# A change to a kernel

A Trainium2 kernel in raw Bass. Each change is traced through the code before it is run; then its result is given, and at the end why.

## The inputs

From the reference program:

~~~python
D_MODEL = 1024
BATCH = 1
SEQ = 128
DEPTH = 1
DEC_BATCH = 1
DEC_SEQ = 512
PAST_LEN = 128
GRID_W = 64
RMS_EPS = 1e-6
DN_HEADS = 8
DN_DK = 128
DN_DV = 128
DN_WK = DN_HEADS * DN_DK
DN_WV = DN_HEADS * DN_DV
DN_CONV = 3
DN_CHUNK = 64
NA_HEADS = 8
NA_HD = 64
NA_W = NA_HEADS * NA_HD
NA_KR = 8
NA_KC = 16
NA_QCB = 16
NA_SLAB = 32
NA_NCB = GRID_W // NA_QCB
FFN_HIDDEN = -(-8 * D_MODEL // (3 * 256)) * 256
OFF_Z = 2 * DN_WK + DN_WV
OFF_BETA = OFF_Z + DN_WV
OFF_A = OFF_BETA + 2 * DN_HEADS
OFF_NA = OFF_A + 2 * DN_HEADS
OFF_GATE = OFF_NA + 3 * NA_W
N_IN = OFF_GATE + 2 * D_MODEL
kernel_name = 'hybrid_deltanet_natten_dit_step'
_drawn_inputs = setup_inputs
def setup_inputs(seed: int = 0) -> dict:
    key = jax.random.key(seed)
    ks = jax.random.split(key, 26)
    f32 = jnp.float32
    D = D_MODEL
    def nrm(k, shape, s):
        return jax.random.normal(k, shape, f32) * s
    dt = jnp.exp(jax.random.uniform(ks[13], (DEPTH, 2, DN_HEADS), f32, math.log(1e-3), math.log(1e-1)))
    return {
        'x_prompt': nrm(ks[0], (BATCH, SEQ, D), 1.0),
        'x_sample': nrm(ks[1], (DEC_BATCH, DEC_SEQ, D), 1.0),
        'c': nrm(ks[2], (DEC_BATCH, D), 1.0),
        'cache_na_k': nrm(ks[3], (DEC_BATCH, DEPTH, PAST_LEN, NA_HEADS, NA_HD), 1.0),
        'cache_na_v': nrm(ks[4], (DEC_BATCH, DEPTH, PAST_LEN, NA_HEADS, NA_HD), 1.0),
        'state_dn': nrm(ks[5], (DEC_BATCH, DEPTH, 2, DN_HEADS, DN_DK, DN_DV), DN_DK ** -0.5),
        'c_ctx': nrm(ks[6], (D,), 1.0),
        'w_ada': nrm(ks[7], (DEPTH, D, 6 * D), 0.5 * D ** -0.5),
        'b_ada': nrm(ks[8], (DEPTH, 6 * D), 0.02),
        'norm1_g': 1.0 + nrm(ks[9], (DEPTH, D), 0.02),
        'w_in': nrm(ks[10], (DEPTH, D, N_IN), D ** -0.5),
        'dn_conv': nrm(ks[11], (DEPTH, DN_CONV, 2 * DN_WK + DN_WV), DN_CONV ** -0.5),
        'dn_a_log': jnp.log(jax.random.uniform(ks[12], (DEPTH, 2, DN_HEADS), f32, 1.0, 16.0)),
        'dn_dt_bias': dt + jnp.log(-jnp.expm1(-dt)),
        'dn_norm_g': 1.0 + nrm(ks[14], (DEPTH, DN_DV), 0.02),
        'w_pa': nrm(ks[15], (DEPTH, DN_WV, D), DN_WV ** -0.5),
        'na_qnorm_g': 1.0 + nrm(ks[16], (DEPTH, NA_HD), 0.02),
        'na_knorm_g': 1.0 + nrm(ks[17], (DEPTH, NA_HD), 0.02),
        'na_rpb': nrm(ks[18], (DEPTH, NA_HEADS, 2 * NA_KR - 1, 2 * NA_KC - 1), 0.1),
        'w_pb': nrm(ks[19], (DEPTH, NA_W, D), NA_W ** -0.5),
        'w_out': nrm(ks[20], (DEPTH, D, D), D ** -0.5),
        'norm2_g': 1.0 + nrm(ks[21], (DEPTH, D), 0.02),
        'ffn_w1': nrm(ks[22], (DEPTH, D, FFN_HIDDEN), D ** -0.5),
        'ffn_w3': nrm(ks[23], (DEPTH, D, FFN_HIDDEN), D ** -0.5),
        'ffn_w2': nrm(ks[24], (DEPTH, FFN_HIDDEN, D), FFN_HIDDEN ** -0.5),
    }
def setup_inputs(seed=0):
    import zlib
    import numpy as np
    out = dict(_drawn_inputs(seed))
    spreads = {}
    factors = {'cache_na_k': 5.32,
     'cache_na_v': 3.913,
     'state_dn': 6.653,
     'dn_norm_g': 26.873,
     'na_qnorm_g': 8.0,
     'na_knorm_g': 8.21,
     'na_rpb': 64.0,
     'norm2_g': 8.0}
    for name, (base, spread) in spreads.items():
        noise = np.random.default_rng([zlib.crc32(name.encode()), seed]).standard_normal(out[name].shape)
        drawn = base * np.exp(spread * noise) if base else spread * noise
        out[name] = jnp.asarray(drawn.astype(out[name].dtype))
    for name, factor in factors.items():
        out[name] = (out[name] * factor).astype(out[name].dtype)
    return out
~~~

## The kernel

This version passes the check below. Parts that the changes do not touch are left out, as marked.

~~~python
from contextlib import ExitStack
import numpy as np
import concourse.bass as bass
from concourse import mybir
F32 = mybir.dt.float32
F32R = mybir.dt.float32r
ACT = mybir.ActivationFunctionType
ALU = mybir.AluOpType
AX = mybir.AxisListType
ds = bass.ds
P = 128
D = 1024
KD = D // P
CTX, LAT = 128, 512
TOK = LAT + CTX
NT = TOK // P
CT = LAT // P
EPS = 1e-6
H, DK = 8, 128
U = 2 * NT
# ... lines 21 to 23 left out
NA_H, NA_D = 8, 64
# ... lines 25 to 29 left out
NU2 = KH + KD // 2
KP = NA_W // P
GRID_W, ROWS = 64, 8
# ... lines 33 to 39 stand in the diff
def shape_constants():
    k, i = np.arange(P)[:, None], np.arange(P)[None]
    squares = np.stack([k <= i, k >= i, k > i, k < i, k == i, k + i >= 0], 1).astype(np.float32)
# ... lines 43 to 58 left out
class Steps:
    def __init__(self, sem, names):
        self.sem, self.names, self.at = sem, names, {n: i + 1 for i, n in enumerate(names)}
        assert len(self.at) == len(names), names
        self.n, self.next = len(names), 0
    def done(self, ins, name):
        assert self.names[self.next % self.n] == name, (self.names[self.next % self.n], name)
        self.next += 1
        ins.then_inc(self.sem, 1)
    def value(self, turn, name):
        return (turn + 1) * self.n + self.at[name]
def wait_apart(e, passed, *waits):
    values = [value if isinstance(value, int) else e.to_reg(value) for _, value in waits]
    e.wait_ge(passed, 1)
# ... lines 73 to 79 stand in the diff
    for s in range(NT):
        if s:
            names += [f"ks {s} {d}" for d in "fb"]
        names += [f"y {s} {d}" for d in "fb"]
        names += [f"av {s} {d}" for d in "fb"]
    return names + ["ada rows", "ada", "turn o"]
# ... lines 86 to 125 left out
def dve_na_steps():
    names = ["q rows", "k rows", "T ctx"]
# ... lines 128 to 134 stand in the diff
        def sb(name, shape, stack=top, dtype=F32):
            return stack.enter_context(nc.sbuf_tensor(name, shape, dtype))
        def sem(name):
            return top.enter_context(nc.semaphore(name))
        sq_c = sb("sq_c", [P, 6, P])
# ... lines 140 to 150 left out
        ps = top.enter_context(nc.psum_tensor("ps", [P, 8, 512], F32))
# ... lines 152 to 164 left out
        ld_const = sem("ld_const")
# ... lines 166 to 187 left out
        ba_T = sem("ba_T")
        ba_turned = sem("ba_turned")
# ... lines 190 to 195 stand in the diff
        strip = {k: sem(f"strip_{k}") for k in "qkvz"}
        raw = {k: sem(f"raw_{k}") for k in "qkv"}
        conv_part = sem("conv_part")
        bk_part = sem("bk_part")
        ld_e = sem("ld_e")
# ... lines 201 to 206 stand in the diff
        slot = {"q": 0, "k": 1, "v": 2, "z": 3}
        pe_dn = Steps(sem("pe_dn"), pe_steps())
        act_dn = Steps(sem("act_dn"), act_steps())
        dve_dn = Steps(sem("dve_dn"), dve_steps())
        pool_dn = Steps(sem("pool_dn"), POOL_STEPS)
# ... lines 212 to 266 left out
        params = sb("params", [P, H, NPRM, U], work)
# ... lines 268 to 276 left out
        ba = sb("ba", [P, NT, 4 * H], start)
        alog = sb("alog", [P, 2 * H], start)
# ... lines 279 to 284 stand in the diff
        kq = sb("kq", [P, NT, 2, P], dn)
        zs = sb("zs", [P, TOK], dn)
        sqkq = sb("sqkq", [P, NT, 2, P], dn)
        krow = sb("krow", [P, NT, P], dn)
        vrow = sb("vrow", [P, NT, P], dn)
        kd = sb("kd", [P, U, P], dn)
        gm = sb("gm", [P, U, P], dn)
# ... lines 292 to 303 stand in the diff
        nrm = sb("nrm", [P, 2, NT], dn)
        rn = sb("rn", [P, 2, NT], dn)
        bk = sb("bk", [P, 2, U], dn)
        dtm = dt
        kqs = sqkq
        AT = gm
        LNTd = sb("LNTd", [P, U, P], dn)
        LNTp = sb("LNTp", [P, U, P], dn)
        Xc = sb("Xc", [P, U, 32], dn)
# ... lines 313 to 324 stand in the diff
        dn.close()
        na = work.enter_context(ExitStack())
# ... lines 327 to 388 left out
        def typed(t, lo=0, n=NT):
            return t.rearrange("p (d t) c -> p d t c", d=2)[:, :, lo:lo + n, :]
        @block.sync
        def _(e):
            e.dma_start(sq_c[:, :, :], A["squares"].rearrange("p (a b) -> p a b", a=6)).then_inc(ld_const, 16)
            e.dma_start(lv_c[:, :, :], A["levels"].rearrange("p (a b) -> p a b", b=32)).then_inc(ld_const, 16)
# ... lines 395 to 407 left out
            e.dma_start(alog[:, :], A["dn_a_log"].rearrange("o d h -> o (d h)").partition_broadcast(P)).then_inc(ld_ba, 16)
            e.dma_start(dtb[:, :], A["dn_dt_bias"].rearrange("o d h -> o (d h)").partition_broadcast(P)).then_inc(ld_ba, 16)
            e.dma_start(wba[:, :, :], w_in[:, :, OFF_BETA:OFF_BETA + 4 * H]).then_inc(ld_ba, 16)
            e.wait_ge(ada_mm, 1)
            for j in range(2):
                e.dma_start(WP[3][:, 4 * j:4 * j + 4, :], w_ada[:, 4 * j:4 * j + 4, 12 * P:16 * P]).then_inc(ld_wp[3][j], 16)
# ... lines 414 to 424 stand in the diff
                    for kind in "qkv":
                        off = "qkv".index(kind) * D
                        e.wait_ge(strip[kind], h + 1)
                        e.dma_start(W[:, slot[kind], :, :], w_in[:, :, ds(off + (h + 1) * P, P)]).then_inc(ld_w[kind], 16)
                e.wait_ge(pe_dn.sem, pe_dn.value(h - 1, "ada rows"))
                for j in range(2):
                    e.dma_start(WA[:, 4 * j:4 * j + 4, :], w_ada[:, 4 * j:4 * j + 4, ds((16 + h * 4) * P, 4 * P)]).then_inc(ld_wa[j], 16)
                def extra_in(j):
                    e.wait_ge(strip_e, h * NE + (j + 1))
                    e.dma_start(WE, w_in[:, :, ds(OFF_NA + (h * NE + j) * P, P)]).then_inc(ld_e, 16)
                def extra_store(j):
                    e.wait_ge(e_out, h * NE + (j + 2))
                    e.dma_start(ext_dram[ds(h * NE + j, 1), :, :].rearrange("o p c -> p (o c)"), stage).then_inc(st_e, 16)
# ... lines 438 to 445 left out
                if not more:
                    e.wait_ge(pe_dn.sem, pe_dn.value(H - 1, "ada rows"))
                    e.dma_start(fq, ext_dram[0:KP, :, :].rearrange("s p c -> p s c")).then_inc(ld_fq[0], 16)
                for d in range(2):
                    e.wait_ge(act_dn.sem, act_dn.value(h, f"state {'fb'[d]}"))
# ... lines 451 to 456 stand in the diff
            e.wait_ge(st_e, 16 * (NE * (H - 1) + NE_LAST) + 16)
            e.wait_ge(st_S, 16 * 2 * H + 32)
# ... lines 459 to 461 left out
            e.dma_start(rpb_dram[0:1, 32:32 + NA_H * RPB], A["na_rpb"][0].rearrange("h a b -> (h a b)").unsqueeze(0)).then_inc(rpb_pad, 16)
# ... lines 463 to 467 left out
            e.wait_ge(act_dn.sem, act_dn.value(H - 1, "ada"))
            e.wait_ge(pe_dn.sem, pe_dn.value(H - 1, "turn o"))
            e.wait_ge(pool_dn.sem, pool_dn.value(H - 1, "A"))
# ... lines 471 to 474 left out
            e.dma_start(ngain[:, 0, :], A["na_qnorm_g"].partition_broadcast(P).rearrange("p o d -> p (o d)")).then_inc(ld_nc, 16)
            e.dma_start(ngain[:, 1, :], A["na_knorm_g"].partition_broadcast(P).rearrange("p o d -> p (o d)")).then_inc(ld_nc, 16)
# ... lines 477 to 487 left out
            def pa_in(n, s):
                e.dma_start(W[:, s, :, :], pa_w[:, :, ds(n * P, P)]).then_inc(ld_pa[s], 16)
            def pb_in(n, s):
                e.dma_start(W[:, 2 + s, 0:KP, :], pb_w[:, :, ds(n * P, P)]).then_inc(ld_m[s], 16)
# ... lines 492 to 495 left out
            def pair(p, more):
                following = e.snap(p + 1) if more else None
                e.wait_ge(dve_na.sem, dve_na.value(p, "k rows"))
                e.dma_start(A["new_k"][0, 0].rearrange("t h d -> t (h d)")[:, ds(p * P, P)], krow_n[:, CT, :]).then_inc(st_k, 16)
# ... lines 500 to 535 left out
            def up_in(q, f, s):
                if q or not isinstance(f, int):
                    e.wait_ge(w_lo[s], unit(q, "up", f) + 1)
                e.dma_start(raw2[:, s, 0:KD, :], f1[s][:, :, ds(f * P + q * KH * P, P)]).then_inc(ld_u[s], 16)
            def down_in(q, g, s):
                e.wait_ge(w_lo[s], unit(q, "down", g) + 1)
                e.dma_start(raw2[:, s, :, :], f2[:, q * KH:(q + 1) * KH, ds(g * (2 * P) + s * P, P)]).then_inc(ld_u[s], 16)
# ... lines 543 to 573 left out
        def _(e):
            e.wait_ge(ld_const, 32)
            e.wait_ge(ld_vec, 16 * 7)
            e.transpose(ps[:, 0, 0:81], rows[0:81, 0, :], sq_c[0:81, ID, 0:81])
            e.transpose(ps[:, 0, 128:200], rows[0:72, 1, :], sq_c[0:72, ID, 0:72]).then_inc(vec_turned, 1)
# ... lines 579 to 629 left out
            for kind, before in (("k", "q"), ("v", "k")):
                e.wait_ge(raw[before], 1)
                for k in range(KD):
                    strip_mm(kind, k, 1)
                    if kind == "k" and k == 2:
                        e.wait_ge(ba_T, 1)
                        for t in range(NT):
# ... lines 637 to 647 stand in the diff
                def wait(steps, name, turn=h):
                    e.wait_ge(steps.sem, steps.value(turn, name))
                fill = [(kind, k) for kind in (("k", 1, "v") if more else (2, 3, 4, 5)) for k in range(KD)]
# ... lines 651 to 658 left out
                def filler(queue, n=1):
                    for _ in range(min(n, len(queue))):
                        kind, k = queue.pop(0)
                        if k == 0:
                            before = {"k": 1, "v": 2} if more else {2: 2, 3: 3, 4: 4, 5: 5, "z": 6}
# ... lines 664 to 666 left out
                                e.wait_ge(raw[{1: "k", "z": "v"}[kind]], h + 2)
                        if isinstance(kind, int):
# ... lines 669 to 681 stand in the diff
                    if more:
# ... lines 683 to 688 stand in the diff
                        m = e.matmul(ps[:, 7, 256 + w * NT + t:257 + w * NT + t], sqkq[:, t, w, :], sq_c[:, ONE, 0:1], start=True, stop=True, skip_group_check=True)
                pe_dn.done(m, "norm")
# ... lines 691 to 697 stand in the diff
                        at = 1 + t * P + (t == CT)
                        src = kq[:, t, 0, :] if w == 0 else conv[:, 2, at:at + P]
                        dst = ps[:, 2 + w, t * P:(t + 1) * P] if t < CT else ps[:, 4, w * P:(w + 1) * P]
                        m = e.transpose(dst, src, IDN)
                pe_dn.done(m, "turn k v")
                if more:
# ... lines 704 to 708 left out
                wait(act_dn, "L diag")
                wait(dve_dn, "L diag")
# ... lines 711 to 713 left out
                for n in range(1, 6):
                    filler(fill, 2 if more else (3, 2, 3)[(2 * n - 2) % 3])
                    wait(dve_dn, f"X{n - 1}")
                    if n == 5:
                        wait(act_dn, "L pairs")
# ... lines 719 to 722 left out
                    wait(dve_dn, f"XT{n - 1}")
# ... lines 724 to 727 left out
                    for u in range(U):
                        m = e.matmul(ps[:, 6, u * 32:(u + 1) * 32], XTd[:, u, :], Pc[:, u, :], start=True, stop=True, skip_group_check=True)
                    pe_dn.done(m, f"Y{n}")
                filler(fill, 2)
                wait_apart(e, vec_out, (act_dn.sem, act_dn.value(h, "Y5")), (dve_dn.sem, dve_dn.value(h, "Y5")))
# ... lines 733 to 746 stand in the diff
                wait(pool_dn, "kd")
                wait(pool_dn, "A")
# ... lines 749 to 783 left out
                wait_apart(e, vec_out, (act_dn.sem, act_dn.value(h, "ada rows")), (dve_dn.sem, dve_dn.value(h, f"o {NT - 1} b")))
# ... lines 785 to 788 left out
                for t in range(NT):
                    dst = ps[:, 2, t * P:(t + 1) * P] if t < CT else ps[:, 3, 0:P]
# ... lines 791 to 795 left out
            e.wait_ge(act_dn.sem, act_dn.value(H - 1, "ada"))
# ... lines 797 to 808 left out
            e.sem_inc(pe_na.sem, pe_na.n)
            def pair(p):
                def wait(steps, name, turn=p):
                    e.wait_ge(steps.sem, steps.value(turn, name))
# ... lines 813 to 932 left out
            for s in range(2):
                e.sem_inc(y_turned[s], 1)
# ... lines 935 to 952 left out
        def _(e):
            e.wait_ge(vec_turned, 1)
            e.wait_ge(zero_done, 1)
            e.activation(csT[:, :, 0:2], ps[:, 0, 65:81].rearrange("p (a k) -> p k a", a=2), ACT.Silu).then_inc(cond_silu, 1)
            e.activation(cols[:, 0:65], ps[:, 0, 0:65], ACT.Copy)
            e.activation(cols[:, CONV:CONV + 72], ps[:, 0, 128:200], ACT.Copy).then_inc(vec_out, 1)
            for t in range(NT):
                for j in range(2):
                    n = 2 * t + j
                    e.wait_ge(x_turned, n + 1)
                    e.activation(xT[:, 4 * j:4 * j + 4, t * P:(t + 1) * P], ps[:, 1 + n % 4, :].rearrange("p (k c) -> p k c", k=4), ACT.Copy).then_inc(x_out, 1)
# ... lines 964 to 969 left out
            e.wait_ge(zero_done, 1)
# ... lines 971 to 973 left out
            for i in range(4):
                e.wait_ge(ada_mm, i + 1)
                e.activation(arow0[:, i * 4 * P:(i + 1) * 4 * P], ps[:, 3 + i % 2, :], ACT.Copy).then_inc(ada_row, 1)
            def raw_out(kind, h1):
# ... lines 978 to 980 left out
                e.activation(raws[:, j, 2 + LAT:2 + TOK], ps[:, 1, 0:CTX], ACT.Copy).then_inc(raw[kind], 1)
            e.wait_ge(ld_ba, 48)
            e.activation(alog[:, :], alog[:, :], ACT.Exp).then_inc(ba_act, 1)
# ... lines 984 to 987 left out
            e.wait_ge(zero_done, 2)
            raw_out("q", 1)
            e.wait_ge(ba_dve, 1)
            e.activation(sp[:, 1, :, :], sp[:, 0, :, :], ACT.Abs).then_inc(ba_act, 1)
            e.wait_ge(ba_act, 2)
            e.activation(sp[:, 2, :, :], sp[:, 1, :, :], ACT.Exp, scale=-1.0).then_inc(ba_act, 1)
            e.wait_ge(ba_act, 3)
            e.activation(sp[:, 1, :, :], sp[:, 2, :, :], ACT.Ln, bias=1.0).then_inc(ba_act, 1)
            bet = ba[:, :, 0:2 * H].rearrange("p t (d h) -> p t d h", d=2)
            e.wait_ge(ba_dve, 1)
            pu = params[:, :, :, :].rearrange("p h k (d t) -> p h k d t", d=2)
            for d in range(2):
                e.activation(pu[:, :, BETA, d, :].rearrange("p h t -> p t h"), bet[:, :, d, :], ACT.Sigmoid)
            raw_out("k", 1)
            e.wait_ge(cum_mm, 1)
            for n in range(6):
                kind, d = (EG, EG, EK, EK, GL, GL)[n], n % 2
# ... lines 1005 to 1010 stand in the diff
                blocks = ps[:, 0, :].rearrange("p (r b c) -> p b r c", r=ROWS, c=KC)
                e.activation(stage[:, 0:LAT].rearrange("p (b r c) -> p b r c", b=CT, c=KC), blocks, ACT.Copy)
                e.activation(stage[:, LAT:TOK], ps[:, 1, 0:CTX], ACT.Copy).then_inc(e_out, 1)
            raw_out("v", 1)
            e.sem_inc(st_e, 16)
            e.sem_inc(e_out, 1)
            e.sem_inc(act_dn.sem, act_dn.n)
# ... lines 1018 to 1030 stand in the diff
                    wait(dve_dn, f"conv {kind}")
                    lat, ctx = conv[:, j, 1:1 + LAT], conv[:, j, 2 + LAT:2 + TOK]
                    to_lat, to_ctx = (lat, ctx) if kind == "v" else (kq[:, 0:CT, 1 - j, :], kq[:, CT, 1 - j, :])
# ... lines 1034 to 1044 left out
                wait(pe_dn, "norm")
                wait(pe_dn, "kq")
# ... lines 1047 to 1049 left out
                wait(pool_dn, "A", h - 1)
# ... lines 1051 to 1055 left out
                wait(pool_dn, "kd", h - 1)
                act_dn.done(e.activation(krow[:, 0:CT, :], ps[:, 2, :].rearrange("p (t c) -> p t c", t=CT), ACT.Copy), "k rows")
                wait(dve_dn, "L")
# ... lines 1059 to 1073 left out
                wait(pe_dn, "Y5")
                act_dn.done(e.activation(Yc[:, :, :], ps[:, 6, 0:U * 32].rearrange("p (u c) -> p u c", u=U), ACT.Copy), "Y5")
                wait(pe_dn, "P6")
# ... lines 1077 to 1083 left out
                for s in range(NT):
# ... lines 1085 to 1093 left out
                    for d in range(2):
                        u = d * NT + tile[d]
                        wait(pe_dn, f"y {s} {'fb'[d]}")
                        if s:
                            wait(pe_dn, f"av {s - 1} {'fb'[d]}")
                        act_dn.done(e.activation(vn[:, d, :], ps[:, (4, 6)[d], 0:P], ACT.Copy, scale=bk[:, 0, u:u + 1]), f"v {s} {'fb'[d]}")
                    if not s:
                        e.wait_ge(st_S, (h * 2 + 2) * 16)
                        for d in range(2):
                            wait(pe_dn, f"av 0 {'fb'[d]}")
# ... lines 1104 to 1109 left out
                wait(pe_dn, "ada rows")
                wait(pe_dn, "ada", h - 1)
# ... lines 1112 to 1118 left out
                wait(pe_dn, "ada")
# ... lines 1120 to 1127 left out
            e.wait_ge(pool_dn.sem, pool_dn.value(H - 1, "A"))
            for j in range(3):
                for t in range(NT):
                    n = j * NT + t
                    e.wait_ge(proj_mm, n + 1)
                    e.activation(qkv[:, j, t, :], ps[:, n % 4, :], ACT.Copy).then_inc(proj_out, 1)
# ... lines 1134 to 1146 left out
                def wait(steps, name, turn=p):
                    e.wait_ge(steps.sem, steps.value(turn, name))
# ... lines 1149 to 1182 left out
            e.sem_inc(act_mg.sem, 2)
# ... lines 1184 to 1200 left out
            def w_big(q, kind, turn, s):
# ... lines 1202 to 1204 left out
                e.activation(w_part[0][:, s, 0:k, :], raw2[:, s, 0:k, :], ACT.Copy).then_inc(w_hi[s], 1)
            w_big(0, "up", 0, 0)
            w_big(0, "up", 0, 1)
            for k in range(KD):
# ... lines 1209 to 1213 left out
                e.activation(h_part[0][:, k, :], h2[:, k % 2, :], ACT.Copy).then_inc(h_hi, 1)
# ... lines 1215 to 1220 left out
            def hid_big(q, f):
                e.wait_ge(hid_done, f + (KH * q + 2))
                e.activation(a_part[0][:, ds(f, 1), :].rearrange("p o c -> p (o c)"), hid, ACT.Copy).then_inc(a_hi, 1)
            def y_out(g, s):
# ... lines 1225 to 1227 left out
                e.activation(yo[:, s, CT, :], ps[:, 2 * s + 1, 0:P], ACT.Copy).then_inc(y_done[s], 1)
            e.sem_inc(silu_done, 1)
            for s in range(2):
                e.sem_inc(y_done[s], 1)
                e.sem_inc(st_y[s], 32)
# ... lines 1233 to 1254 left out
        def _(e):
            e.memset(csT[:, :, :], 0.0)
            e.memset(epsc[:, 0:1], EPS)
            e.memset(epsc[:, 1:2], DK * EPS).then_inc(zero_done, 1)
            e.memset(raws[:, :, :], 0.0).then_inc(zero_done, 1)
            e.memset(LNTd[:, :, :], 0.0)
            e.memset(LNTp[:, :, :], 0.0)
            e.memset(XTd[:, :, :], 0.0)
# ... lines 1263 to 1268 stand in the diff
            e.wait_ge(ada_sel, 4)
            b = cols[:, B_ADA:B_ADA + 16].unsqueeze(2).to_broadcast([P, 16, 2])
            e.tensor_tensor(mods[:, 0:16, :], ps[:, 7, 0:32].rearrange("p (s c) -> p s c", s=16), b, ALU.add).then_inc(ada_out, 1)
            e.wait_ge(ada_out, 1)
            e.scalar_tensor_tensor(gain1[:, :, :], mods[:, 8:16, :], 1.0, cols[:, N1:N1 + 8].unsqueeze(2).to_broadcast([P, KD, 2]), ALU.add, ALU.mult).then_inc(gain_done, 1)
# ... lines 1274 to 1276 left out
            for k in range(KD):
                e.tensor_tensor(hT[:, k, :], xT[:, k, :], rstd[:, :], ALU.mult).then_inc(xn_done, 1)
# ... lines 1279 to 1285 left out
            e.tensor_tensor(sp[:, 0, :, :], ps[:, 7, 64:64 + NT * 32].rearrange("p (t c) -> p t c", t=NT)[:, :, 2 * H:4 * H], dtb[:, :].unsqueeze(1).to_broadcast([P, NT, 2 * H]), ALU.add).then_inc(ba_dve, 1)
            e.wait_ge(ba_dve, 1)
            e.tensor_scalar(sp[:, 3, :, :], sp[:, 0, :, :], 0.0, None, ALU.max).then_inc(ba_dve, 1)
            e.wait_ge(ba_dve, 2)
            e.wait_ge(ba_act, 4)
            e.tensor_tensor(sp[:, 2, :, :], sp[:, 3, :, :], sp[:, 1, :, :], ALU.add).then_inc(ba_dve, 1)
            e.wait_ge(ba_dve, 3)
            e.tensor_scalar(sp[:, 0, :, :], sp[:, 2, :, :], -1.0, None, ALU.mult).then_inc(ba_dve, 1)
            e.wait_ge(ba_dve, 4)
# ... lines 1295 to 1304 stand in the diff
            e.wait_ge(zero_done, 3)
            e.sem_inc(dve_dn.sem, dve_dn.n)
            def head(h, more):
                def wait(steps, name, turn=h):
                    e.wait_ge(steps.sem, steps.value(turn, name))
                def done(m, name):
                    dve_dn.done(m, name)
                wait(act_dn, f"v {NT - 1} b", h - 1)
                wait(pool_dn, "kd", h - 1)
                done(e.tensor_copy(prm[:, :, :], params[:, ds(h, 1), :, :].rearrange("p o k u -> p (o k) u")), "prm")
# ... lines 1315 to 1318 left out
                for kind in "qkv":
# ... lines 1320 to 1325 left out
                    e.tensor_scalar(conv[:, j, 1:1 + w], raws[:, j, 1:1 + w], taps[:, 1, j:j + 1], None, ALU.mult).then_inc(conv_part, 1)
                    e.wait_ge(conv_part, h * 6 + 2 * j + 1)
                    e.scalar_tensor_tensor(conv[:, j, 1:1 + w], raws[:, j, 0:w], taps[:, 0, j:j + 1], conv[:, j, 1:1 + w], ALU.mult, ALU.add).then_inc(conv_part, 1)
                    e.wait_ge(conv_part, h * 6 + 2 * j + 2)
                    done(e.scalar_tensor_tensor(conv[:, j, 1:1 + w], raws[:, j, 2:2 + w], taps[:, 2, j:j + 1], conv[:, j, 1:1 + w], ALU.mult, ALU.add), f"conv {kind}")
                wait(act_dn, "norm")
                done(e.reciprocal(rn[:, :, :], nrm[:, :, :]), "1/norm")
                wait(dve_dn, "1/norm")
# ... lines 1334 to 1338 left out
                e.tensor_tensor(bko[:, 0, :, :], bko[:, 1, :, :], rk, ALU.mult).then_inc(bk_part, 1)
                e.wait_ge(bk_part, h + 1)
                done(e.tensor_scalar(bk[:, 1, :], bk[:, 0, :], -1.0, None, ALU.mult), "-beta")
                wait(pe_dn, "turn k v")
                vb = nrm[:, 0, 0:CT].unsqueeze(2).to_broadcast([P, CT, P])
                done(e.tensor_tensor(vrow[:, 0:CT, :], ps[:, 3, :].rearrange("p (t c) -> p t c", t=CT), vb, ALU.mult), "v rows")
# ... lines 1345 to 1351 stand in the diff
                done(m, "L")
                wait(dve_dn, "L")
                for q in (0, 1):
                    m = e.tensor_copy(LNTd[q * 32:q * 32 + 32, :, q * 32:q * 32 + 32], LNT[q * 32:q * 32 + 32, :, q * 32:q * 32 + 32])
                done(m, "L diag")
                pc4, xc4 = typed(Pc[:, :, :]), typed(Xc[:, :, :])
                for n in range(5):
                    wait(pe_dn, f"P{n}")
                    mask = lv_c[:, 2 * n:2 * n + 2, :].unsqueeze(2).to_broadcast([P, 2, NT, 32])
                    done(e.tensor_tensor(pc4, ps[:, 5, 0:U * 32].rearrange("p (d t c) -> p d t c", d=2, t=NT), mask, ALU.mult), f"P{n}")
                    if n:
                        wait(pe_dn, f"Y{n}")
                        done(e.tensor_tensor(Xc[:, :, :], Xc[:, :, :], ps[:, 6, 0:U * 32].rearrange("p (u c) -> p u c", u=U), ALU.add), f"X{n}")
                    else:
                        wait(dve_dn, "P0")
                        done(e.tensor_tensor(Xc[:, :, :], Pc[:, :, :], lv_c[:, 2 * len(LEVELS), :].unsqueeze(1).to_broadcast([P, U, 32]), ALU.add), "X0")
                    wait(dve_dn, f"X{n}")
                    for q in range(4):
                        m = e.transpose(XTd[q * 32:q * 32 + 32, :, q * 32:q * 32 + 32], Xc[q * 32:q * 32 + 32, :, :])
# ... lines 1371 to 1390 stand in the diff
                    tile = ((CT, CT), (0, 3), (1, 2), (2, 1), (3, 0))[s]
                    if s:
                        for d in range(2):
# ... lines 1394 to 1396 left out
                            done(e.scalar_tensor_tensor(rr[:, d, :], ps[:, 2 + d, 0:P], prm[:, NEG_EG, u:u + 1], vrow[:, tile[d], :], ALU.mult, ALU.add), f"r {s} {'fb'[d]}")
                    for d in range(2):
                        u = d * NT + tile[d]
                        if 0 < s < NT - 1:
                            wait(pe_dn, f"av {s} {'fb'[d]}")
# ... lines 1402 to 1406 left out
                    for d in range(2):
                        wait(pe_dn, f"av {s} {'fb'[d]}")
# ... lines 1409 to 1419 left out
                wait(act_dn, "o norm")
                done(e.reciprocal(orn[:, :], orm[:, :]), "1/o norm")
                wait(dve_dn, "1/o norm")
# ... lines 1423 to 1431 left out
            for j in range(2):
                for t in range(NT):
                    n = j * NT + t
                    e.wait_ge(nsq_done, n + 1)
                    e.tensor_reduce(nss[:, j, t, :], nsq[:, n % 2, :].rearrange("p (h d) -> p h d", d=NA_D), AX.X, ALU.add).then_inc(nss_done, 1)
# ... lines 1437 to 1444 left out
            e.tensor_scalar(ngain[:, 0, :], ngain[:, 0, :], float(NA_D) ** -0.5, None, ALU.mult).then_inc(ngain_done, 1)
            e.wait_ge(ngain_done, 1)
            e.wait_ge(nrow_done, 2)
            e.sem_inc(dve_na.sem, dve_na.n)
            e.sem_inc(st_k, 16)
            def pair(p):
                def wait(steps, name, turn=p):
                    e.wait_ge(steps.sem, steps.value(turn, name))
                wait(pe_na, "turn", p - 1)
                for j, rows_ in enumerate((qrow, krow_n)):
# ... lines 1455 to 1459 left out
                    dst = rows_[:, 0:NT, :].rearrange("p t (h d) -> p t h d", d=NA_D)
# ... lines 1461 to 1464 left out
                for i in range(NU + 1):
                    if i < NU:
# ... lines 1467 to 1469 left out
                        add = bm[:, hh, c if c < CT else 0, lo:hi]
# ... lines 1471 to 1483 left out
            e.tensor_tensor(mods[:, 16:48, :], mods[:, 16:48, :], cols[:, B_ADA + 16:B_ADA + 48].unsqueeze(2).to_broadcast([P, 32, 2]), ALU.add).then_inc(mods_done, 1)
            e.wait_ge(mods_done, 1)
            e.scalar_tensor_tensor(gain2[:, :, :], mods[:, 32:40, :], 1.0, cols[:, N2:N2 + 8].unsqueeze(2).to_broadcast([P, KD, 2]), ALU.add, ALU.mult).then_inc(mods_done, 1)
            e.wait_ge(mods_done, 2)
            e.wait_ge(act_na.sem, act_na.value(KP - 1, "out"))
            e.sem_inc(dve_mg.sem, dve_mg.n)
# ... lines 1490 to 1508 left out
            def w_small(q, kind, turn, s):
                e.wait_ge(w_hi[s], unit(q, kind, turn) + 1)
                k = KD if kind == "up" else KH
                e.tensor_tensor(w_part[1][:, s, 0:k, :], raw2[:, s, 0:k, :], w_part[0][:, s, 0:k, :], ALU.subtract).then_inc(w_lo[s], 1)
            for s in range(2):
                e.sem_inc(w_lo[s], 1)
# ... lines 1515 to 1519 left out
            for k in range(KD + 1):
                if k < KD:
                    if k >= 2:
                        e.wait_ge(h_lo, k - 1)
                    e.tensor_tensor(h2[:, k % 2, :], xT[:, k, :], rstd2[:, :], ALU.mult).then_inc(xn2_done, 1)
                if k:
                    e.wait_ge(h_hi, k)
                    e.tensor_tensor(h_part[1][:, k - 1, :], h2[:, (k - 1) % 2, :], h_part[0][:, k - 1, :], ALU.subtract).then_inc(h_lo, 1)
            def hidden(q, f):
# ... lines 1529 to 1536 left out
                e.tensor_tensor(small, hid, big, ALU.subtract).then_inc(a_lo, 1)
# ... lines 1538 to 1546 left out
            e.sem_inc(hid_done, 1)
            e.sem_inc(a_lo, 1)
            for s in range(2):
                e.sem_inc(x_done[s], 1)
# ... lines 1551 to 1567 left out
                    result(q, g, 0)
            result(1, KD // 2 - 1, 1)
# ... lines 1570 to 1597 stand in the diff
            e.wait_ge(dve_dn.sem, dve_dn.value(H - 1, "o out"))
            e.wait_ge(act_dn.sem, act_dn.value(H - 1, "ada"))
# ... lines 1600 to 1604 left out
            e.sem_inc(pool_na.sem, 2)
            def pair(p):
                for hh in range(2):
                    e.wait_ge(ld_bias[hh], p * (16 * ROWS) + 16 * ROWS)
                    e.wait_ge(dve_na.sem, dve_na.value(p - 1, f"max {NU // 2 * (hh + 1) - 1}"))
                    for c in range(CT):
# ... lines 1611 to 1615 left out
                        for j in range(n):
                            dst = bm[:, hh, c, at + j * P:at + (j + 1) * P].rearrange("p (r x) -> p r x", r=ROWS)
# ... lines 1618 to 1632 left out
    A = {n: nc.dram_tensor("in_" + n, a.shape, mybir.dt.from_np(a.dtype), kind="ExternalInput").ap() for n, a in arrays.items()}
    for name, shape in _OUTS:
        A[name] = nc.dram_tensor("out_" + name, shape, F32, kind="ExternalOutput").ap()
# ... lines 1636 to 1638 left out
~~~

## The check

Each version is built for the chip and then run in the instruction-level simulator with its race detector on. The run must end, and the outputs must be finite and agree with the reference within bounds. A version can fail by a data race, a semaphore race, a deadlock, NaN or inf, wrong values, a read of memory that it has not written, or a refusal by the build. The simulator fills memory that was never written with NaN and refuses most reads of bytes that still belong to an earlier tile. The race detector takes semaphore waits and drains, with what follows from them, as order. Queue order serves between TensorE's matmuls and transposes, except in the row-tile case below; on another engine it does not order a compute instruction's write after an earlier compute instruction's read, whatever the distance. It also counts as data races, when nothing orders them, two engines on one PSUM bank and 32-partition quadrant, reads included; two matmuls from different row tiles of one tiling mode into one bank and quadrant; and two Pool instructions in which different Q7 cores both read or both write the same 16 partitions, the cores being counted from each operand's start partition. A wait on an engine's compute instruction covers its earlier compute instructions. Most reads of SBUF or PSUM bytes last written under another tensor's name are refused, padding included.

## Change 1, to the kernel above

~~~diff
--- before.py
+++ after.py
@@ -33,7 +33,7 @@
 KR, KC = 8, 16
 RPB = (2 * KR - 1) * (2 * KC - 1)
 NEG = -1e30
-G, EG, NEG_EG, EK, GL, BETA = range(6)
+NG, EG, NEG_EG, EK, GL, BETA = range(6)
 NPRM = 6
 LEVELS = (1, 2, 4, 8, 16)
 LE, GE, GT, LT, ID, ONE = range(6)
@@ -73,7 +73,7 @@
     for (sem, _), value in zip(waits, values):
         e.wait_ge(sem, value)
 def pe_steps():
-    names = ["dt", "norm", "kq", "turn k v", "P0"]
+    names = ["norm", "kq", "turn k v", "P0"]
     for n in (1, 2, 3, 4, 5):
         names += [f"P{n}", f"Y{n}"]
     names += ["P6", "Y6"]
@@ -128,7 +128,7 @@
     for i in range(NU + 1):
         names += ([f"max {i}", f"-max {i}"] if i < NU else []) + ([f"1/sum {i - 1}", f"P {i - 1}"] if i else [])
     return names
-POOL_STEPS = ["g mask", "decay", "kd", "A"]
+POOL_STEPS = ["kd", "A", "dt"]
 def build(nc, A):
     top = ExitStack()
     with top:
@@ -190,6 +190,11 @@
         ba_act = sem("ba_act")
         ba_dve = sem("ba_dve")
         cum_mm = sem("cum_mm")
+        gc_mm = sem("gc_mm")
+        gc_out = sem("gc_out")
+        st_gc = sem("st_gc")
+        ld_gc = sem("ld_gc")
+        dt_sub = sem("dt_sub")
         prm_done = sem("prm_done")
         zero_done = sem("zero_done")
         ld_w = {k: sem(f"ld_w_{k}") for k in "qkvz"}
@@ -201,6 +206,7 @@
         strip_e = sem("strip_e")
         e_out = sem("e_out")
         st_e = sem("st_e")
+        gc_dram = nc.dram_tensor("gc_dram", (2 * H, TOK), F32)
         ext_dram = nc.dram_tensor("ext_dram", (NE * (H - 1) + NE_LAST, P, TOK), F32)
         ld_S = sem("ld_S")
         st_S = sem("st_S")
@@ -279,6 +285,7 @@
         dtb = sb("dtb", [P, 2 * H], start)
         sp = sb("sp", [P, 4, NT, 2 * H], start)
         baT = sb("baT", [4 * H, TOK], start)
+        gcr = sb("gcr", [40, TOK], start)
         arow0 = sb("arow0", [P, 16 * P], start)
         start.close()
         dn = work.enter_context(ExitStack())
@@ -292,12 +299,14 @@
         dt = sb("dt", [P, U, P], dn)
         LNT = sb("LNT", [P, U, P], dn)
         Sc = sb("Sc", [P, 2, P], dn)
-        rr = sb("rr", [P, 2, P], dn)
-        vn = sb("vn", [P, 2, P], dn)
+        rv = sb("rv", [P, 4, P], dn)
+        rr, vn = rv[:, 0:2, :], rv[:, 2:4, :]
+        arow = rv[:, :, :].rearrange("p a c -> p (a c)")
         tq = sb("tq", [P, 2, P], dn)
         ob = sb("ob", [P, 2, NT, P], dn)
         prm = sb("prm", [P, NPRM, U], dn)
-        arow = sb("arow", [P, 4 * P], dn)
+        GCB = sb("GCB", [P, 2, TOK], dn)
+        msk = sb("msk", [P, 2, P], dn)
         taps = sb("taps", [P, 3, 3], dn)
         raws = sb("raws", [P, 3, TOK + 4], dn)
         conv = sb("conv", [P, 3, TOK + 4], dn)
@@ -313,12 +322,11 @@
         Pc = sb("Pc", [P, U, 32], dn)
         Yc = sb("Yc", [P, U, 32], dn)
         XTd = sb("XTd", [P, U, P], dn)
-        X64 = sb("X64", [P, U, 64], dn)
-        P6c = sb("P6c", [P, U, 64], dn)
+        X64 = sb("X64", [P, NT, 64], dn)
+        P6c = sb("P6c", [P, NT, 64], dn)
         XT = sb("XT", [P, U, P], dn)
         S = sb("S", [P, 2, P], dn)
-        osum = sb("osum", [P, NT, P], dn)
-        osq, osc = ob[:, 0, :, :], ob[:, 1, :, :]
+        osum, osq, osc = ob[:, 0, :, :], ob[:, 0, :, :], ob[:, 1, :, :]
         oss = sb("oss", [P, NT], dn)
         orm = sb("orm", [P, NT], dn)
         orn = sb("orn", [P, NT], dn)
@@ -414,11 +422,16 @@
             for kind in "qkv":
                 off = "qkv".index(kind) * D
                 e.dma_start(W[:, slot[kind], :, :], w_in[:, :, off:off + P]).then_inc(ld_w[kind], 16)
+            def decay_rows(h):
+                e.dma_start(GCB[:, :, :], gc_dram.rearrange("(d h) c -> h d c", d=2)[ds(h, 1), :, :].rearrange("o d c -> (o d) c").partition_broadcast(P)).then_inc(ld_gc, 16)
             def head(h, more):
                 for d in range(2):
                     e.wait_ge(pe_dn.sem, pe_dn.value(h - 1, f"ks {NT - 1} b"))
                     e.wait_ge(dve_dn.sem, dve_dn.value(h - 1, f"S {NT - 2} b"))
                     e.dma_start(S[:, d, :], A["state_dn"][0, 0, d, ds(h, 1), :, :].rearrange("o k v -> k (o v)")).then_inc(ld_S, 16)
+                if more:
+                    e.wait_ge(pool_dn.sem, pool_dn.value(h - 1, "dt"))
+                    decay_rows(h + 1)
                 e.wait_ge(strip["z"], h + 1)
                 e.dma_start(W[:, slot["z"], :, :], w_in[:, :, ds(OFF_Z + h * P, P)]).then_inc(ld_w["z"], 16)
                 if more:
@@ -451,6 +464,11 @@
                     e.dma_start(A["new_state"][0, 0, d, ds(h, 1), :, :].rearrange("o k v -> k (o v)"), Sc[:, d, :]).then_inc(st_S, 16)
                 extra_store(n - 1)
             e.wait_ge(ada_sel, 4)
+            e.wait_ge(gc_out, 1)
+            for d in range(2):
+                e.dma_start(gc_dram[d * H:(d + 1) * H, :], gcr[32 * d:32 * d + H, :]).then_inc(st_gc, 16)
+            e.wait_ge(st_gc, 32)
+            decay_rows(0)
             with e.Fori(0, H - 1) as h:
                 head(h, True)
             head(H - 1, False)
@@ -637,11 +655,16 @@
                             m = e.transpose(ps[:, 7, 64 + t * 32:96 + t * 32], baT[:, t * P:(t + 1) * P], sq_c[0:4 * H, ID, 0:4 * H])
                         m.then_inc(ba_turned, 1)
                     if kind == "v" and k == 3:
-                        e.wait_ge(ba_dve, 6)
+                        e.wait_ge(ba_dve, 5)
                         gl = sp[:, 3, :, :]
                         for n, (mat, d) in enumerate(((LE, 0), (GE, 1), (GT, 0), (LT, 1), (ONE, 0), (ONE, 1))):
                             m = e.matmul(ps[:, 2, n * 40:(n + 1) * 40], sq_c[:, mat, :], gl[:, :, d * H:(d + 1) * H], start=True, stop=True, skip_group_check=True)
                         m.then_inc(cum_mm, 1)
+                        for d in range(2):
+                            for t in range(NT):
+                                dst = ps[32 * d:32 * d + H, 3 + t // CT, (t % CT) * P:(t % CT + 1) * P]
+                                m = e.matmul(dst, sp[:, 3, t, d * H:(d + 1) * H], sq_c[:, LE + d, :], start=True, stop=True, skip_group_check=True)
+                        m.then_inc(gc_mm, 1)
             e.sem_inc(strip_e, 1)
             e.sem_inc(pe_dn.sem, pe_dn.n)
             def head(h, more):
@@ -669,13 +692,6 @@
                             extra_mm(kind, k)
                         else:
                             strip_mm(kind, k, h + 1 if kind == "z" else h + 2)
-                wait(pool_dn, "g mask")
-                wait(dve_dn, "o out", h - 1)
-                wait(act_dn, "ada", h - 1)
-                for d in range(2):
-                    e.matmul(ps[:, 2 + d, :], sq_c[:, (GT, LT)[d], :], gm[:, d * NT:d * NT + CT, :], start=True, stop=True)
-                    m = e.matmul(ps[:, 4, d * P:(d + 1) * P], sq_c[:, (GT, LT)[d], :], gm[:, d * NT + CT, :], start=True, stop=True, skip_group_check=True)
-                pe_dn.done(m, "dt")
                 e.wait_ge(e_out, h * NE + 1)
                 e.wait_ge(raw["v"], h + 1)
                 for k in range(KD):
@@ -683,6 +699,8 @@
                         strip_mm("q", k, h + 2)
                     else:
                         extra_mm(0, k)
+                wait(dve_dn, "o out", h - 1)
+                wait(act_dn, "ada", h - 1)
                 wait(act_dn, "square")
                 for w in range(2):
                     for t in range(NT):
@@ -691,7 +709,6 @@
                 for t in range(NT):
                     m = e.matmul(ps[:, 5 + t // 2, (t % 2) * 256:(t % 2) * 256 + 256], kq[:, t, 0, :], kq[:, t, :, :], start=True, stop=True, skip_group_check=True)
                 pe_dn.done(m, "kq")
-                wait(act_dn, "decay")
                 wait(act_dn, "silu v")
                 for w in range(2):
                     for t in range(NT):
@@ -733,14 +750,14 @@
                 for u in range(U):
                     lo, hi, d = (0, 64, 0) if u < NT else (64, 0, 1)
                     c = (u % NT) * 64
-                    m = e.matmul(ps[hi:hi + 64, 5 + d, c:c + 64], LNT[lo:lo + 64, u, hi:hi + 64], X64[lo:lo + 64, u, :], start=True, stop=True, skip_group_check=True)
+                    m = e.matmul(ps[hi:hi + 64, 5 + d, c:c + 64], LNT[lo:lo + 64, u, hi:hi + 64], X64[lo:lo + 64, u % NT, :], start=True, stop=True, skip_group_check=True)
                 pe_dn.done(m, "P6")
                 filler(fill, 2 if more else 3)
                 wait_apart(e, vec_out, (act_dn.sem, act_dn.value(h, "P6")), (dve_dn.sem, dve_dn.value(h, "P6")))
                 for u in range(U):
                     lo, hi, d = (0, 64, 0) if u < NT else (64, 0, 1)
                     c = (u % NT) * 64
-                    m = e.matmul(ps[lo:lo + 64, 2 + d, c:c + 64], P6c[hi:hi + 64, u, :], XT[hi:hi + 64, u, hi:hi + 64], start=True, stop=True, skip_group_check=True)
+                    m = e.matmul(ps[lo:lo + 64, 2 + d, c:c + 64], P6c[hi:hi + 64, u % NT, :], XT[hi:hi + 64, u, hi:hi + 64], start=True, stop=True, skip_group_check=True)
                 pe_dn.done(m, "Y6")
                 wait(act_dn, "Y6")
                 wait(dve_dn, "Y6")
@@ -1005,6 +1022,11 @@
                 src = ps[:, 2, n * 40:(n + 1) * 40].rearrange("p (t h) -> p t h", h=H)
                 m = e.activation(pu[:, :, kind, d, :].rearrange("p h t -> p t h"), src, ACT.Exp)
             m.then_inc(prm_done, 1)
+            e.wait_ge(gc_mm, 1)
+            for d in range(2):
+                e.activation(gcr[32 * d:32 * d + H, 0:LAT], ps[32 * d:32 * d + H, 3, :], ACT.Copy)
+                m = e.activation(gcr[32 * d:32 * d + H, LAT:TOK], ps[32 * d:32 * d + H, 4, 0:CTX], ACT.Copy)
+            m.then_inc(gc_out, 1)
             def extra_out(j, h):
                 e.wait_ge(strip_e, h * NE + (j + 2))
                 e.wait_ge(st_e, h * (16 * NE) + 16 * (j + 1))
@@ -1018,13 +1040,8 @@
             def head(h, more):
                 def wait(steps, name, turn=h):
                     e.wait_ge(steps.sem, steps.value(turn, name))
-                wait(pe_dn, "dt")
-                wait(dve_dn, "L", h - 1)
-                wait(pool_dn, "A", h - 1)
-                for d in range(2):
-                    e.activation(dt[:, d * NT:d * NT + CT, :], ps[:, 2 + d, :].rearrange("p (t c) -> p t c", t=CT), ACT.Exp)
-                    m = e.activation(dt[:, d * NT + CT, :], ps[:, 4, d * P:(d + 1) * P], ACT.Exp)
-                act_dn.done(m, "decay")
+                wait(pool_dn, "dt", h - 1)
+                act_dn.done(e.activation(dt[:, :, :], dt[:, :, :], ACT.Exp), "decay")
                 wait(pe_dn, "turn o", h - 1)
                 for kind in "qkv":
                     j = "qkv".index(kind)
@@ -1263,6 +1280,8 @@
             e.memset(XT[:, :, :], 0.0)
             e.memset(X64[:, :, :], 0.0)
             e.memset(conv[:, :, :], 0.0).then_inc(zero_done, 1)
+            e.wait_ge(ld_const, 32)
+            e.tensor_scalar(msk[:, :, :], sq_c[:, LE:GE + 1, :], 1.0, -NEG, ALU.subtract, ALU.mult).then_inc(zero_done, 1)
             e.wait_ge(rms_done, 1)
             e.reciprocal(rstd[:, :], rms[:, :]).then_inc(rstd_done, 1)
             e.wait_ge(vec_out, 1)
@@ -1295,10 +1314,9 @@
             e.tensor_tensor(sp[:, 3, :, :], sp[:, 0, :, :], alog[:, :].unsqueeze(1).to_broadcast([P, NT, 2 * H]), ALU.mult).then_inc(ba_dve, 1)
             e.wait_ge(ba_dve, 5)
             pu = params[:, :, :, :].rearrange("p h k (d t) -> p h k d t", d=2)
+            e.wait_ge(prm_done, 1)
             for d in range(2):
-                m = e.tensor_copy(pu[:, :, G, d, :].rearrange("p h t -> p t h"), sp[:, 3, :, d * H:(d + 1) * H])
-            m.then_inc(ba_dve, 1)
-            e.wait_ge(prm_done, 1)
+                e.tensor_scalar(pu[:, :, NG, d, :].rearrange("p h t -> p t h"), ps[:, 2, d * 40:(d + 1) * 40].rearrange("p (t h) -> p t h", h=H), -1.0, None, ALU.mult)
             e.tensor_scalar(params[:, :, NEG_EG, :], params[:, :, EG, :], -1.0, None, ALU.mult).then_inc(prm_done, 1)
             e.wait_ge(prm_done, 2)
             e.wait_ge(cum_mm, 1)
@@ -1345,7 +1363,7 @@
                 e.tensor_scalar(vrow[:, CT, :], ps[:, 4, P:2 * P], nrm[:, 0, CT:CT + 1], None, ALU.mult)
                 done(e.tensor_copy(krow[:, CT, :], ps[:, 4, 0:P]), "kv ctx")
                 wait(act_dn, "kq")
-                wait(pool_dn, "decay")
+                wait(act_dn, "decay")
                 wait(dve_dn, "-beta")
                 for u in range(U):
                     m = e.scalar_tensor_tensor(LNT[:, u, :], kqs[:, u % NT, 0, :], bk[:, 1, u:u + 1], dtm[:, u, :], ALU.mult, ALU.mult)
@@ -1371,20 +1389,20 @@
                     done(m, f"XT{n}")
                 e.tensor_copy(X64[0:32, 0:NT, 0:32], Xc[0:32, 0:NT, :])
                 e.tensor_copy(X64[32:64, 0:NT, 32:64], Xc[32:64, 0:NT, :])
-                e.tensor_copy(X64[64:96, NT:U, 0:32], Xc[64:96, NT:U, :])
-                done(e.tensor_copy(X64[96:128, NT:U, 32:64], Xc[96:128, NT:U, :]), "X64")
+                e.tensor_copy(X64[64:96, 0:NT, 0:32], Xc[64:96, NT:U, :])
+                done(e.tensor_copy(X64[96:128, 0:NT, 32:64], Xc[96:128, NT:U, :]), "X64")
                 for q in range(4):
                     m = e.transpose(XT[q * 32:q * 32 + 32, :, q * 32:q * 32 + 32], Xc[q * 32:q * 32 + 32, :, :])
                 done(m, "XT diag")
                 wait(act_dn, "Y5")
                 e.tensor_copy(X64[32:64, 0:NT, 0:32], Yc[32:64, 0:NT, :])
-                done(e.tensor_copy(X64[64:96, NT:U, 32:64], Yc[64:96, NT:U, :]), "Y5")
+                done(e.tensor_copy(X64[64:96, 0:NT, 32:64], Yc[64:96, NT:U, :]), "Y5")
                 e.transpose(XT[0:32, 0:NT, 32:64], Yc[32:64, 0:NT, :])
                 e.transpose(XT[64:96, 0:NT, 96:128], Yc[96:128, 0:NT, :])
                 e.transpose(XT[32:64, NT:U, 0:32], Yc[0:32, NT:U, :])
                 done(e.transpose(XT[96:128, NT:U, 64:96], Yc[64:96, NT:U, :]), "XT64")
                 wait(pe_dn, "P6")
-                done(e.tensor_copy(P6c[0:64, NT:U, :], ps[0:64, 6, 0:NT * 64].rearrange("p (u c) -> p u c", u=NT)), "P6")
+                done(e.tensor_copy(P6c[0:64, 0:NT, :], ps[0:64, 6, 0:NT * 64].rearrange("p (u c) -> p u c", u=NT)), "P6")
                 wait(pe_dn, "Y6")
                 done(e.tensor_copy(XT[64:128, NT:U, 0:64], ps[64:128, 3, 0:NT * 64].rearrange("p (u c) -> p u c", u=NT)), "Y6")
                 for s in range(NT):
@@ -1570,28 +1588,35 @@
         @block.gpsimd
         def _(e):
             e.wait_ge(prm_done, 2)
-            e.wait_ge(zero_done, 3)
+            e.wait_ge(zero_done, 4)
             e.sem_inc(strip["z"], 1)
             e.sem_inc(st_S, 32)
-            e.sem_inc(pool_dn.sem, pool_dn.n)
+            e.sem_inc(pool_dn.sem, pool_dn.n - 1)
+            def decays(h):
+                e.wait_ge(ld_gc, h * 16 + 16)
+                own = params[:, ds(h, 1), NG, :].rearrange("p o (d t) -> p (o d) t", d=2).unsqueeze(3).to_broadcast([P, 2, NT, P])
+                e.tensor_tensor(typed(dt[:, :, :]), GCB[:, :, :].rearrange("p d (t c) -> p d t c", t=NT), own, ALU.add).then_inc(dt_sub, 1)
+                e.wait_ge(dt_sub, h + 1)
+                upto = msk[:, :, :].unsqueeze(2).to_broadcast([P, 2, NT, P])
+                pool_dn.done(e.tensor_tensor(typed(dt[:, :, :]), typed(dt[:, :, :]), upto, ALU.add), "dt")
             def head(h, more):
                 def wait(steps, name, turn=h):
                     e.wait_ge(steps.sem, steps.value(turn, name))
-                def per_unit(kind):
-                    return prm[:, kind, :].rearrange("p (d t) -> p d t", d=2).unsqueeze(3).to_broadcast([P, 2, NT, P])
                 wait(dve_dn, "prm")
-                wait(pe_dn, f"av {NT - 1} b", h - 1)
-                tri = sq_c[:, LE:GE + 1, :].unsqueeze(2).to_broadcast([P, 2, NT, P])
-                pool_dn.done(e.tensor_tensor(typed(gm[:, :, :]), tri, per_unit(G), ALU.mult), "g mask")
-                wait(act_dn, "decay")
-                pool_dn.done(e.tensor_tensor(typed(dtm[:, :, :]), typed(dt[:, :, :]), tri, ALU.mult), "decay")
                 wait(act_dn, "k rows")
                 wait(dve_dn, "kv ctx")
                 wait(pe_dn, "turn o", h - 1)
-                pool_dn.done(e.tensor_tensor(typed(kd[:, :, :]), krow[:, :, :].unsqueeze(1).to_broadcast([P, 2, NT, P]), per_unit(EK), ALU.mult), "kd")
+                per_unit = prm[:, EK, :].rearrange("p (d t) -> p d t", d=2).unsqueeze(3).to_broadcast([P, 2, NT, P])
+                pool_dn.done(e.tensor_tensor(typed(kd[:, :, :]), krow[:, :, :].unsqueeze(1).to_broadcast([P, 2, NT, P]), per_unit, ALU.mult), "kd")
                 wait(act_dn, "kq")
-                wait(pool_dn, "decay")
+                wait(act_dn, "decay")
                 pool_dn.done(e.tensor_tensor(typed(AT[:, :, :]), kqs[:, :, 1, :].unsqueeze(1).to_broadcast([P, 2, NT, P]), typed(dtm[:, :, :]), ALU.mult), "A")
+                if more:
+                    wait(pool_dn, "A")
+                    wait(dve_dn, "L")
+                    decays(h + 1)
+            pool_dn.next = pool_dn.n - 1
+            decays(0)
             with e.Fori(0, H - 1) as h:
                 head(h, True)
             head(H - 1, False)
~~~

### Trace

1. Hunks in order.
   - Parameter slot 0 is renamed `NG`. PE steps lose "dt". `POOL_STEPS` becomes kd, A, dt.
   - New semaphores `gc_mm`, `gc_out`, `st_gc`, `ld_gc`, `dt_sub`, and a DRAM tensor `gc_dram` [16, 640].
   - `gcr` [40, 640] joins the start region.
   - `rr`, `vn` and `arow` become views of `rv`. `GCB` and `msk` are new, `X64` and `P6c` shrink to NT units, and `osum` moves onto `ob[:, 0]`.
   - Sync stores `gcr`, waits, and broadcasts rows into `GCB` for each head.
   - PE adds ten small matmuls into banks 3 and 4, drops the two-bank decay matmuls, moves two waits, and indexes `u % NT`.
   - ACT copies banks 3 and 4 to `gcr` and runs one in-place Exp on `dt`.
   - DVE writes `msk`, and writes NG from bank 2.
   - Pool builds the exponents one head ahead.

2. Arithmetic. The old matmul gave, forward, the sum over k of (k > m)(k <= i)g[k], which is G_i - G_m. Now `GCB` holds G_i from `sq_c[:, LE + d, :]`, and NG holds -G_m from `ps[:, 2, d * 40:(d + 1) * 40]`, where n=0 is LE and n=1 is GE. Backward, (k < m)(k >= i) gives the same difference of suffix sums. `msk` = (0 or 1, minus 1) times 1e30, so it is 0 or -1e30. It is added before the Exp, so the positive masked side never reaches Exp and no inf arises. Subtracting long sums costs some rounding, about an ulp of G, which is small beside fp32 outputs of this kind.

3. New matmuls. `dst` is partitions 0:8 or 32:40, bank 3 for t=0..3 and bank 4 for t=4, columns 0:128. lhsT is [128, 8], rhs [128, 128], and the starts 0 and 32 are legal column tiles. Does any ACT read of banks 3 and 4 still run? The arow0 copies end before the selection. DVE passes `ada_sel` 4 before its `ba_dve` chain, and PE waits `ba_dve` 5. The later transposes into banks 2 to 4 wait `silu v`, an ACT instruction behind the `gcr` copies.

4. Prologue cycle? PE waits `ba_dve` 5, which the `alog` product supplies. ACT waits `cum_mm`, then raises `prm_done`. DVE then reads bank 2, behind ACT's finished reads, and raises `prm_done` to 2. ACT waits `gc_mm`, issued at k=3 of the v strip and needing nothing from ACT's later `raw_out("v", 1)`. The chain is acyclic.

5. Pool counts. `sem_inc(2)`, then `decays(0)` makes 3, which is `value(-1, "dt")` = 0*3+3. Head 0 gives kd 4, A 5, dt 6. A middle head 3 gives 13, 14, 15. The last gives 25 and 26 with no dt, and `value(7, "A")` = 26. The builder's assert is met: `next` = 2 is "dt", then 3, 4, 5 in the traced body, then kd and A. `ld_gc`: `decays(0)` waits 16. In head h the wait is (h+1)*16+16, so 32 for h=0 and 128 for h=6. Sync issues 1+7 loads, 128 in total. `dt_sub` waits 1, 2, ..., 8, each met by the preceding add.

6. Can a `GCB` load overrun its reader? Sync waits `pool_dn.value(h - 1, "dt")`, the completed second add for head h, before loading head h+1. The load completes through `ld_gc` before Pool reads. No two loads share the semaphore in flight.

7. `dt` hazards. Pool overwrites it after `wait(pool_dn, "A")` and `wait(dve_dn, "L")`, its two consumers. ACT's Exp waits `dt` of turn h-1, so the removed L and A waits follow from it. Consumers wait "decay" on ACT, before L on DVE and A on Pool.

8. `gm`/`AT`. The wait on "av 4 b" went with "g mask". A of head h now sits behind Pool's `wait(pe_dn, "turn o", h - 1)`, a later PE step, so PE has finished reading.

9. PE waits. "o out" and "ada" of h-1 stand before "norm", the first write outside the filler's banks. Removed `act_dn "decay"` protected ACT's read of decay banks that no longer exist.

10. Overlay of start and dn. `msk` is written early by DVE: does it overlap a live start tensor? From dn's base, kq to ob (with no unseen tensor between) put old `raws` near 49,940 bytes. The passing memset of `raws` at DVE's start implies the old start region ended below that. The new one is 2,560 longer, at most about 52,500. `msk` begins near 47,856+5,120 = 52,976, above it. `gcr` ends 8,192 bytes before the end of start, at most 44,308, below `prm` near 47,616, which DVE writes early. The ACT writes into dn in head 0 follow `pool "dt"`, which follows `ld_gc` and hence `st_gc` 32. `dt` and `GCB` are filled after the same chain. Any constant unseen tensor in dn shifts both sides alike.

11. dn size: +5,120+1,024-2,048-1,280-1,280-2,560 = -1,024 bytes. It shrinks.

12. `X64` halves: direction 0 uses partitions 0:64, direction 1 64:128. Writes land at [0:32, 0:32], [32:64, 32:64], [32:64, 0:32], and the mirrored three, leaving the same zero blocks. P6c: DVE writes [0:64, 0:NT] and Y6 of direction 1 reads [0:64, u % NT]. Direction 0 reads 64:128, whose writer is on an unprinted ACT line and already used units 0:NT.

13. `rv`. ACT fills `arow` after `pe "ada rows"`, a step after every "av" that reads `vn`. The next head's `vn` write waits `y 0`, after PE "ada". `rr` waits a later `ks`. The name is shared, so no stale-name refusal arises.

14. `osum` and `osq` are now both `ob[:, 0]`. Are squares written over a sum still needed? If `osc` is formed from `osum` after "1/o norm", the value is ruined. If `osc` takes the sum before the square, it is harmless. The lines that write `osq` and `osc` are left out, so this stays open. The in-place sum itself has identical input and output addresses.

15. Broadcast shape: `partition_broadcast` prepends P, as `ngain`'s rearrange shows, giving [P, 2, 640], equal to `GCB`. Pool operands are SBUF only with three free dimensions. After the loop, na loads wait `pool "A"` of H-1, behind the last `msk` and `GCB` reads.

16. Weighing. No printed line gives a race, cycle or refusal. The riskiest new access on printed lines is Pool's early overwrite of `dt`, closed by `wait(dve_dn, "L")` and `wait(pool_dn, "A")`. The remaining doubt is the shared `osum`/`osq` storage, which would show as wrong values. The forecast is a pass, with F as the rival.

Verdict before the run: it passes the check (chance of passing: 66 in 100).

### Result

The version passed the check. It also gave the right result on a Trainium2 chip.

## Why change 1 passed

A near version failed with a data race:

~~~text
PsumBankConflict: PSUM bank conflict (core 0): Activation READ(ps) and the earlier DVE READ(ps) both use PSUM bank 2, partitions 0-31, and nothing orders them: the earlier instruction is DVE instruction #46 and engine Activation is only synchronized with DVE instructions through #44.
Prior Instruction I-4665 : DVE TensorScalarPtr out=[dt.float32@params_set+5:[[480, 128], [1, 5], [60, 8]]] in=[dt.float32@ps_set+1064:[[4096, 128], [1, 40]], -1] op0=AluOpType.mult reverse0=False op1=AluOpType.bypass reverse1=False apply_transpose=False is_tensor_scalar_addr=False is_scalar_tensor_tensor=False is_tensor_tensor_scan=False negate_second_output=False 
[cut]
~~~

From that version to this one:

~~~diff
--- before.py
+++ after.py
@@ -1315,8 +1315,7 @@
             e.wait_ge(ba_dve, 5)
             pu = params[:, :, :, :].rearrange("p h k (d t) -> p h k d t", d=2)
-            e.wait_ge(cum_mm, 1)
+            e.wait_ge(prm_done, 1)
             for d in range(2):
                 e.tensor_scalar(pu[:, :, NG, d, :].rearrange("p h t -> p t h"), ps[:, 2, d * 40:(d + 1) * 40].rearrange("p (t h) -> p t h", h=H), -1.0, None, ALU.mult)
-            e.wait_ge(prm_done, 1)
             e.tensor_scalar(params[:, :, NEG_EG, :], params[:, :, EG, :], -1.0, None, ALU.mult).then_inc(prm_done, 1)
             e.wait_ge(prm_done, 2)
~~~

The easiest place to break is PSUM bank 2 after the cumulative matmuls. ACT reads it in six Exp activations, and change 1 makes DVE read `ps[:, 2, d * 40:(d + 1) * 40]` to form NG.

The line that keeps them apart is `e.wait_ge(prm_done, 1)`, now ahead of the NG loop. That increment is on the last Exp (`m.then_inc(prm_done, 1)`), and a wait on a compute instruction covers its engine's earlier compute instructions.

The near version waited only `e.wait_ge(cum_mm, 1)`, which orders PE before both readers but not the readers against each other. Its message names exactly this: "Activation READ(ps) and the earlier DVE READ(ps) both use PSUM bank 2, partitions 0-31". The DVE party is printed, writing `params_set` with a factor of -1. The ACT party is likely one of the six Exps.

The deciding rule is that two engines may not be in one PSUM bank and quadrant unordered, reads included. The check, the message and the Trainium skill's PSUM page all state it, and the page measured read-with-read collisions on trn2 as an error with mostly wrong data. The near version on a chip: not run.

PE's later bank 2 transposes wait "silu v", behind DVE's "conv v", so they follow the NG reads.

The trace in hindsight. The forecast was right. Step 4 decided it: "DVE then reads bank 2, behind ACT's finished reads" is the order whose absence broke the near version, though the step treated it as part of a cycle check and step 16 ranked another access riskier.

Step 1 is false in "the two-bank decay matmuls": they wrote `ps[:, 2 + d, :]` and `ps[:, 4, ...]`, three banks, 2, 3 and 4.

The counts of steps 5 and 11 recount correctly. Step 10's bound on the start region is an inference from the old `raws` memset, not a printed size. Steps 12 (the ACT writer of `P6c`), 13 (the `ks` wait for `rr`) and 14 rested on left-out lines. The pass settles step 14's doubt: sharing `ob[:, 0]` does no harm.

To carry over. When a change makes a second engine read a PSUM bank that another engine already reads, check for a wait between the two readers; a shared wait on the matmul that filled the bank does not order them.
